# A change to a kernel

A Trainium2 kernel in raw Bass. Each change is traced through the code before it is run; then its result is given, and at the end why.

## The inputs

From the reference program:

~~~python
D_MODEL = 2048
BATCH = 1
SEQ = 256
DEPTH = 1
CHUNK = 64
HEAD_DIM = 64
N_HEADS_SWA = 16
N_KV_SWA = 4
N_HEADS_FOX = 16
WINDOW = 128
WINDOW_CHUNKS = WINDOW // CHUNK
Q_BLOCK = 128
ROPE_THETA = 10000.0
D_FF = 5632
CONV_W = 3
EPS = 1e-5
NEG_INF = -1e30
MIX_WIDTH = (N_HEADS_SWA + N_HEADS_FOX) * HEAD_DIM
SWA_Q = N_HEADS_SWA * HEAD_DIM
SWA_KV = N_KV_SWA * HEAD_DIM
FOX_W = N_HEADS_FOX * HEAD_DIM
IN_SPLITS = (SWA_Q, SWA_KV, SWA_KV, FOX_W, FOX_W, FOX_W, N_HEADS_FOX)
IN_WIDTH = SWA_Q + 2 * SWA_KV + 3 * FOX_W + N_HEADS_FOX
kernel_name = "hymba_swa_sink_fox_convffn"
_drawn_inputs = setup_inputs
def setup_inputs(seed: int = 0) -> dict:
    key = jax.random.key(seed)
    ks = jax.random.split(key, 14)
    f32 = jnp.float32
    x = jax.random.normal(ks[0], (BATCH, SEQ, D_MODEL), f32)
    norm_mix = 1.0 + 0.02 * jax.random.normal(ks[1], (DEPTH, D_MODEL), f32)
    w_in = jax.random.normal(ks[2], (DEPTH, D_MODEL, IN_WIDTH), f32) * D_MODEL ** -0.5
    sinks = 0.5 * jax.random.normal(ks[3], (DEPTH, N_HEADS_SWA), f32)
    b_f = jax.random.uniform(ks[4], (DEPTH, N_HEADS_FOX), f32, 1.0, 5.0)
    w_o = jax.random.normal(ks[5], (DEPTH, MIX_WIDTH, D_MODEL), f32) * MIX_WIDTH ** -0.5
    norm_ffn = 1.0 + 0.02 * jax.random.normal(ks[6], (DEPTH, D_MODEL), f32)
    w_up = jax.random.normal(ks[7], (DEPTH, D_MODEL, 2 * D_FF), f32) * D_MODEL ** -0.5
    conv_w = jax.random.normal(ks[8], (DEPTH, CONV_W, 2 * D_FF), f32) * CONV_W ** -0.5
    conv_b = 0.01 * jax.random.normal(ks[9], (DEPTH, 2 * D_FF), f32)
    w_down = jax.random.normal(ks[10], (DEPTH, D_FF, D_MODEL), f32) * D_FF ** -0.5
    norm_final = 1.0 + 0.02 * jax.random.normal(ks[11], (D_MODEL,), f32)
    return {"x": x, "norm_mix": norm_mix, "w_in": w_in, "sinks": sinks, "b_f": b_f,
            "w_o": w_o, "norm_ffn": norm_ffn, "w_up": w_up, "conv_w": conv_w,
            "conv_b": conv_b, "w_down": w_down, "norm_final": norm_final}
def setup_inputs(seed=0):
    import zlib
    import numpy as np
    out = dict(_drawn_inputs(seed))
    spreads = {}
    factors = {'norm_mix': 5.78, 'sinks': 8.0, 'norm_ffn': 3.85, 'conv_b': 8.0, 'norm_final': 2.909}
    for name, (base, spread) in spreads.items():
        noise = np.random.default_rng([zlib.crc32(name.encode()), seed]).standard_normal(out[name].shape)
        drawn = base * np.exp(spread * noise) if base else spread * noise
        out[name] = __import__('jax').numpy.asarray(drawn.astype(out[name].dtype))
    for name, factor in factors.items():
        out[name] = (out[name] * factor).astype(out[name].dtype)
    return out
~~~

## The kernel

This version passes the check below. Parts that the changes do not touch are left out, as marked.

~~~python
import numpy as np
import concourse.bass as bass
from concourse import mybir
from contextlib import ExitStack
F32 = mybir.dt.float32
R32 = mybir.dt.float32r
ALU = mybir.AluOpType
ACT = mybir.ActivationFunctionType
AX = mybir.AxisListType
P = 128
D = 2048
S = 256
KB = D // P
MT = S // P
HD = 64
NKV = 4
NH = 16
F = 5632
FB = F // P
EPS = 1e-5
QSCALE = HD ** -0.5
COL_QA, COL_KA, COL_VA = 0, 1024, 1280
COL_QF, COL_KF, COL_VF, COL_F = 1536, 2560, 3584, 4608
RING = 4
WARM = 9
WARM_AGAIN = 6
LEAD = 3
TILE = 1024
VA_COLS = 256 + NH
SLOT = 4 * VA_COLS
QUADS = 4
UP_PAIRS = FB // 4
QUAD_STEPS = 8
UP_DVE_STEPS = 10
GROUPS = D // 512
DOWN_TILES = FB // 2
T_QUAD = 8
QUAD_TILES = 16
VALUE_TILES = tuple(range(12, 16))
T_WO = T_QUAD + QUADS * QUAD_TILES
PAIRS = KB // 2
# ... lines 42 to 48 stand in the diff
SUMS_AFTER = ((9, 10, 11, 13, 14, 15, 17, 18, 19, 20), (4, 5, 7, 8, 9, 10, 12, 13, 14, 15))
EXTRA = 2
COMBINE = {0: (0,), 1: (1, 2), 2: (3,), 3: (4,)}
A11, A21, A12, A22 = (0, 0), (0, 1), (1, 0), (1, 1)
S2, S4, S3, S1 = range(4)
def down_plan():
    plan = []
    for g in range(2):
        for i, (half, kt) in enumerate((half, kt) for half in range(2) for kt in PLAIN_KT):
            plan.append((g, "plain", half, kt))
            if i in SUMS_AFTER[g]:
                plan += [(g, "sums", part, SUM_KT[SUMS_AFTER[g].index(i)]) for part in range(4)]
    return plan
DOWN = down_plan()
DOWN_END = len(DOWN)
T_END = T_DOWN + DOWN_END
GROUP_END = [max(t for t, d in enumerate(DOWN) if d[0] == g) + 1 for g in range(2)]
SUMS_END = [max(t for t, d in enumerate(DOWN) if d[0] == g and d[1] == "sums") + 1 for g in range(2)]
def sums_index(t):
    return sum(1 for d in DOWN[:t] if d[1] == "sums" and d[2] == 0)
def raw_slot(t):
    return t % RING if t < 4 * RING else (t - 3 * RING) % (RING + EXTRA)
def raw_before(t):
    return [s for s in range(t) if raw_slot(s) == raw_slot(t)]
def slot_loads(t):
    slot = raw_slot(t)
    return (T_DOWN // RING * 16 + (32 if slot % 2 == 0 else 0) if slot < RING else 0) + 16 * (len(raw_before(t)) + 1)
TSUMS = 2 * len(SUM_KT)
TSUM_TURNS = TSUMS // 2
TURN_DMAS = 10
assert TSUMS % 2 == 0
def turn_tile(turn, k):
    first, last = T_WO + 8, T_DOWN - 2
    return first + (turn * TURN_DMAS + k) * (last - first) // (TSUM_TURNS * TURN_DMAS)
WO_ORDER = [(0, 0), (0, 1), (0, 2), (0, 4), (0, 5), (0, 6), (1, 0), (1, 1), (1, 2), (1, 4),
            (1, 5), (0, 3), (0, 7), (1, 6), (1, 3), (1, 7)] + [(n, p) for n in (2, 3) for p in range(PAIRS)]
WO_LAST = [max(s for s, (g, _) in enumerate(WO_ORDER) if g == n) for n in range(GROUPS)]
WO_FIRST = [min(s for s, (g, _) in enumerate(WO_ORDER) if g == n) for n in range(GROUPS)]
BLOCK = 32
SIDE = P // BLOCK
PARTS_A, PARTS_F, PARTS_Y = 16 * SIDE, 2 * 16 * SIDE, 16 * SIDE
WO_TILES = len(WO_ORDER)
MOVES = {0: (0, 5), 1: (5, 9), 2: (9, 13), 3: (13, SIDE * SIDE)}
SUMS_AHEAD = 6
def step_of(j, v, per, c):
    return j * (2 * per) + (v * per + c)
Y_TURNED = 4
Y_OUT = LEAD + RING
NEXT = QUAD_TILES
PE_SCORES = 13
SOFTMAX = 14
DVE_NORM_A = 15
ACT_EXP = {15: 0, NEXT: 1}
DVE_NORM = {NEXT: 0, NEXT + 1: 1}
TURN_A = NEXT
TURN = {NEXT + 1: 0, NEXT + 2: 1}
# ... lines 105 to 134 left out
def program(nc, x, norm_mix, w_in, sinks, b_f, w_o, norm_ffn, w_up, conv_w, conv_b, w_down, norm_final,
            ident_c, tri_c, mask_b_c, cos_c, sin_c, out):
    ctx = ExitStack()
    with ctx:
# ... lines 139 to 147 left out
        nat = sb("nat", [P, MT, D])
# ... lines 149 to 210 left out
        gfin = sb("gfin", [P, D])
# ... lines 212 to 223 left out
        z_gain = sb("z_gain", [P, MT, 512])
# ... lines 225 to 241 left out
        d_id, d_nrm, d_cnv, d_cst, d_tab, d_gf, d_out = (sem(n) for n in (
            "d_id", "d_nrm", "d_cnv", "d_cst", "d_tab", "d_gf", "d_out"))
# ... lines 244 to 269 left out
        z_s, zsq_s, z_tot, z_root, z_rms, fin_a, fin_d, part_s, last_s = (sem(n) for n in (
            "z_s", "zsq_s", "z_tot", "z_root", "z_rms", "fin_a", "fin_d", "part_s", "last_s"))
# ... lines 272 to 293 left out
        rows = flat[:, D:D + 5 * P].rearrange("p (j n) -> p j n", j=5)
# ... lines 295 to 306 left out
        ss3 = small[:, 8:16].rearrange("p (m g) -> p m g", m=2)
        part3 = small[:, 16:18]
        root3 = small[:, 18:20]
        r3 = small[:, 20:22]
# ... lines 311 to 321 left out
        def _(sp):
            def load_x(c):
                for m in range(MT):
                    sp.dma_start(nat[:, m, c * 512:(c + 1) * 512],
                                 x[0, m * P:(m + 1) * P, c * 512:(c + 1) * 512]).then_inc(d_x[c], 16)
            def load(t, slot, dst, src):
                sp.wait_ge(lo_done, t - (RING - 1))
                sp.dma_start(dst, src).then_inc(d_w[slot], 16)
            def blocks_out(part, q, landed):
                c0, n = quarters[part]
                sp.wait_ge(pt_s, q * 3 + (part + 1))
                for a in range(SIDE):
                    sp.dma_start(flat[:, c0 + a * n * BLOCK:c0 + (a + 1) * n * BLOCK],
                                 prob_t[a * BLOCK:(a + 1) * BLOCK, c0:c0 + n * P].rearrange("p (b x) -> p b x", b=SIDE)).then_inc(landed, 16)
# ... lines 336 to 345 left out
            for kt in range(4):
                va_slot, ka_slot = 2 * kt % RING, (2 * kt + 1) % RING
                if kt == 0:
                    load_x(0)
                    sp.dma_start(rows[0:KB, 0], norm_mix.rearrange("a (b p) -> (a b) p", p=P)).then_inc(d_nrm, 16)
                if 2 * kt >= RING:
                    sp.wait_ge(lo_done, 2 * kt - (RING - 1))
                sp.dma_start(with_gates(raw, va_slot)[:, :, 0:256], win[kt][:, :, COL_VA:COL_VA + 256]).then_inc(d_w[va_slot], 16)
                sp.dma_start(with_gates(raw, va_slot)[:, :, 256:VA_COLS], win[kt][:, :, COL_F:COL_F + NH]).then_inc(d_w[va_slot], 16)
                if 2 * kt >= RING:
                    sp.wait_ge(lo_done, 2 * kt + 1 - (RING - 1))
                sp.dma_start(narrow(raw, ka_slot), win[kt][:, :, COL_KA:COL_KA + 256]).then_inc(d_w[ka_slot], 16)
                if kt < 3:
                    load_x(kt + 1)
            for dst, src in ((cos_t[:], cos_c), (sin_t[:], sin_c), (tri_f[:], tri_c), (mask_b[:], mask_b_c)):
                sp.dma_start(dst, src).then_inc(d_tab, 16)
            def quad(j, attend):
                for n, col in enumerate((COL_QA, COL_KF, COL_QF, COL_VF)):
                    load_unit(j, n, j * 256 + col, attend)
                    if n == 2:
                        sp.wait_ge(nft_out, 16)
                        sp.wait_ge(fcum_s, 1)
                        sp.wait_ge(trig_s, 2)
                        sp.dma_start(key_bias[:, bass.ds(j * 4, 4), P:384],
                                     nft_dram[bass.ds(j * 4, 4)].partition_broadcast(P)).then_inc(d_bias, 16)
            quad(0, False)
            with sp.Fori(1, QUADS) as j:
                quad(j, True)
            def y_out(s):
                if s in WO_LAST:
                    n = WO_LAST.index(s)
                    sp.wait_ge(yturn_s, n + 1)
                    for a in range(SIDE):
                        c0 = n % 2 * 1024 + a * 256
                        sp.dma_start(flat[:, c0:c0 + 256],
                                     prob_t[a * BLOCK:(a + 1) * BLOCK, n % 2 * 1024:(n % 2 + 1) * 1024].rearrange(
                                         "p (b x) -> p b x", b=SIDE)).then_inc(d_y[n % 2], 16)
            def up_loads(j, first):
                for v in range(2):
                    for kt in range(UP_TILES):
                        load(step_of(j, v, UP_TILES, T_UP + kt), kt % RING, wide(raw, kt % RING),
                             wup[kt][:, :, bass.ds(j * 512 + v * F, 512)])
                        if first and v == 0:
                            y_out(WO_TILES + kt - Y_OUT)
            for s, (n, pair) in enumerate(WO_ORDER):
                load(T_WO + s, s % RING, wide(raw, s % RING), wo[pair][:, :, n * 512:(n + 1) * 512])
                attention(s + NEXT, QUADS - 1)
                y_out(s - Y_OUT)
            up_loads(0, True)
            with sp.Fori(1, UP_PAIRS) as j:
                up_loads(j, False)
            for t, (g, kind, part, kt) in enumerate(DOWN):
                if t < RING:
                    sp.wait_ge(lo_done, T_DOWN + t - (RING - 1))
                elif raw_before(t):
                    sp.wait_ge(lo_done, T_DOWN + raw_before(t)[-1] + 1)
                else:
                    sp.wait_ge(glo_s, UP_PAIRS)
                dst = down_raw(t)[:, 0:TILE]
                if kind == "plain" or part == 0:
                    sp.dma_start(dst.rearrange("p (c n) -> p c n", c=2),
                                 wdn[kt][:, :, (2 * g + part) * 512:(2 * g + part + 1) * 512]).then_inc(d_w[raw_slot(t)], 16)
                elif part == 1:
                    sp.dma_start(dst[:, 512:TILE], wdn[kt][:, 1, (2 * g + 1) * 512:(2 * g + 2) * 512]).then_inc(d_w[raw_slot(t)], 16)
                else:
                    j = sums_index(t - part)
# ... lines 412 to 427 stand in the diff
            pool.wait_ge(d_x[1], 32)
            for j in range(3):
                pool.dma_start(rows[0:2 * FB, 1 + j], conv_w[0, j].rearrange("(b p) -> b p", p=P)).then_inc(d_cnv, 16)
            pool.dma_start(rows[0:2 * FB, 4], conv_b.rearrange("a (b p) -> (a b) p", p=P)).then_inc(d_cnv, 16)
            for dst, src in ((nsink[:, 0], sinks[0].partition_broadcast(P)), (nsink[:, 1], sinks[0].partition_broadcast(P)), (bf_b[:], b_f[0].partition_broadcast(P))):
                pool.dma_start(dst, src).then_inc(d_cst, 16)
            for c in range(4):
                pool.wait_ge(d_x[c], 32)
            def weights(j):
                g = j // len(SUM_KT)
                return wdn[SUM_KT[j % len(SUM_KT)]], slice(g * TILE, (g + 1) * TILE), slice(g * TILE + 512, (g + 1) * TILE)
            def one_at_a_time(turn, step, i):
                if 5 * turn + step > 0:
                    pool.wait_ge(t_done[i], 16 * (5 * turn + step))
                pool.wait_ge(mm_done, turn_tile(turn, 2 * step + i))
            def sums_ready(turn):
                for i in range(2):
                    pool.wait_ge(t_done[i], 16 * 5 * (turn + 1))
                    if 2 * turn + i > 0:
                        pool.wait_ge(tsum_s, 2 * turn + i)
                    pool.memset(small[:, 94:95], 0.0).then_inc(tsum_s, 1)
            def weight_sums(turn):
                for i in range(2):
                    j = 2 * turn + i
                    w, both, right = weights(j)
                    one_at_a_time(turn, 0, i)
                    pool.dma_start(t13_dram[j], w[:, 0, both]).then_inc(t_done[i], 16)
                for i in range(2):
                    j = 2 * turn + i
                    w, both, right = weights(j)
                    one_at_a_time(turn, 1, i)
                    pool.dma_start(t42_dram[j], w[:, 1, both]).then_inc(t_done[i], 16)
                for i in range(2):
                    j = 2 * turn + i
                    w, both, right = weights(j)
                    one_at_a_time(turn, 2, i)
                    pool.dma_start(t13_dram[j].rearrange("p (c n) -> p c n", c=2), w[:, :, right],
                                   accum_op=ALU.add).then_inc(t_done[i], 16)
                for i in range(2):
                    j = 2 * turn + i
                    one_at_a_time(turn, 3, i)
                    pool.dma_start(t42_dram[j, :, 512:TILE], t13_dram[j, :, 0:512], accum_op=ALU.add).then_inc(t_done[i], 16)
                for i in range(2):
                    j = 2 * turn + i
                    one_at_a_time(turn, 4, i)
                    pool.dma_start(t42_dram[j, :, 0:512], t42_dram[j, :, 512:TILE], accum_op=ALU.add).then_inc(t_done[i], 16)
                sums_ready(turn)
            def copy_group_a(j):
                pool.tensor_copy(kq[:], kta[:, bass.ds(j, 1), :].rearrange("p a n -> p (a n)"))
                pool.tensor_copy(vq, va[:, :, bass.ds(j * HD, HD)])
                pool.tensor_copy(nsq[:].rearrange("p h g e -> p g e h"),
                                 nsink[:, :, bass.ds(j * 4, 4)].rearrange("p g (e h) -> p g e h", h=2)).then_inc(quad_s, 1)
            pool.wait_ge(nft_s, 1)
            pool.dma_start(nft_dram, nft[:]).then_inc(nft_out, 16)
            pool.wait_ge(fcum_s, 1)
# ... lines 483 to 495 left out
            pool.dma_start(gfin[:], norm_final.partition_broadcast(P)).then_inc(d_gf, 16)
        @block.scalar
        def _(act):
# ... lines 499 to 522 left out
            def square(m):
# ... lines 524 to 527 left out
                st.done(act.activation(flat[:, 0:D], nat[:, m, :], ACT.Square, accum_out=ss1[:, m:m + 1]))
# ... lines 529 to 565 left out
            act.activation(root1, ss1, ACT.Sqrt, bias=eps, scale=1.0 / D).then_inc(rms1_root, 1)
# ... lines 567 to 582 left out
            def attention(s, q):
                if s == SOFTMAX:
                    act.wait_ge(maxa_s, q + 1)
                    for i in range(8):
                        act.activation(prob_a[:, i], sc_a[:, i], ACT.Exp, bias=stat_a[:, 0, i:i + 1],
                                       accum_out=stat_a[:, 1, i:i + 1])
                    act.activation(stat_a[:, 3], stat_a[:, 2], ACT.Exp).then_inc(expa_s, 1)
                if s in ACT_EXP:
                    p = ACT_EXP[s]
                    act.wait_ge(negmax_s, q * 2 + (p + 1))
                    for t, (c0, c1) in enumerate(((0, 128), (128, 384))):
                        for h in range(2):
                            pr = prob_f[:, p, h, c0:c1]
                            ins = act.activation(pr, pr, ACT.Exp, bias=stat_f[:, p, 0, 2 * t + h:2 * t + h + 1],
                                                 accum_out=stat_f[:, p, 1, 2 * t + h:2 * t + h + 1])
# ... lines 598 to 654 left out
            def y_squares(n):
                if n > 0:
                    act.wait_ge(ysq_s, MT * n)
                for m in range(MT):
                    act.wait_ge(y_s, 2 * n + m + 1)
                    act.activation(ysq[:, m], nat[:, m, n * 512:(n + 1) * 512], ACT.Square,
                                   accum_out=ss2[:, m, n:n + 1]).then_inc(ysq_s, 1)
# ... lines 662 to 673 left out
            def root_of_squares(s):
                if s == 1:
                    act.wait_ge(y2_tot, 1)
                    act.activation(root2, tot2, ACT.Sqrt, bias=eps, scale=1.0 / D).then_inc(y2_root, 1)
# ... lines 678 to 733 left out
                up_step(j, 0, False)
                up_step(j, 1, False)
            def squares(n):
                if n > 0:
                    act.wait_ge(zsq_s, n)
                for m in range(MT):
                    act.wait_ge(z_s, 2 * n + (m + 5))
                    ins = act.activation(z_gain[:, m], nat[:, m, n * 512:(n + 1) * 512], ACT.Square,
                                         accum_out=ss3[:, m, n:n + 1])
                ins.then_inc(zsq_s, 1)
            def down_hi(t):
                slot = t % RING
                g, kind, part, kt = DOWN[t]
                c0 = 512 if kind == "sums" and part == 1 else 0
                act.wait_ge(d_w[raw_slot(t)], slot_loads(t))
                act.wait_ge(mm_done, T_DOWN + t - (RING - 1))
                act.activation(hi[:, slot, c0:TILE], down_raw(t)[:, c0:TILE], ACT.Copy).then_inc(hi_done, 1)
            def sums_hi(q):
                act.wait_ge(s_fp, 4 * q + 4)
                act.activation(s_hi[:, q], sums[:, 0:384], ACT.Copy)
                act.activation(g_hi[:, 2 * SUM_KT[q], P:2 * P], sums[:, 384:512], ACT.Copy).then_inc(shi_s, 1)
            last_step = (UP_PAIRS - 1, 1)
            half = SIDE * SIDE // 2
            for t in range(DOWN_END):
                if t == 6:
                    act.activation(small[:, 24:25], eps, ACT.Sqrt)
                if t + LEAD < DOWN_END:
                    down_hi(t + LEAD)
                if t < 2:
                    ins = move_blocks(*last_step, t * half // 2, (t + 1) * half // 2, T_DOWN)
                if t == 1:
                    ins.then_inc(moved_s, 1)
                if t == 1:
                    silu_gate(UP_PAIRS - 1)
                if t in (3, 4):
                    conv_first(*last_step, t - 3)
                if t == 9:
                    gated_hi(UP_PAIRS - 1)
                if 0 < t < GROUP_END[0] - SUMS_AHEAD and DOWN[t + SUMS_AHEAD][:3] == (0, "sums", 0):
                    sums_hi(sums_index(t + SUMS_AHEAD))
                for g in range(2):
                    if t == SUMS_END[g]:
                        act.wait_ge(mm_done, T_DOWN + SUMS_END[g])
                        if g == 0:
                            act.wait_ge(slo_s, len(SUM_KT))
                        act.activation(sums_of[g], p1, ACT.Copy).then_inc(first_s, 1)
                if t == SUMS_END[1]:
                    squares(0)
                if t == SUMS_END[1] + 1:
                    squares(1)
                if t == SUMS_END[1] + 3:
                    squares(2)
            act.wait_ge(part_s, 1)
            for m in range(MT):
                if m == 0:
                    act.wait_ge(z_s, 2 * 3 + 5)
# ... lines 790 to 796 stand in the diff
                act.wait_ge(z_rms, m + 4)
                for c0, c1 in zip(OUT_CUTS[0:2], OUT_CUTS[1:3]):
                    act.activation(nat[:, m, c0:c1], nat[:, m, c0:c1], ACT.Copy, scale=r3[:, m:m + 1]).then_inc(fin_a, 1)
            act.wait_ge(fin_a, 4)
            act.dma_start(out[0, P:2 * P, OUT_CUTS[1]:OUT_CUTS[2]], nat[:, 1, OUT_CUTS[1]:OUT_CUTS[2]]).then_inc(d_out, 16)
        @block.vector
        def _(dve):
            st = Steps(dve, dve_step)
            def split_lo(t, slot, paired=False):
                dve.wait_ge(hi_done, t + 1)
                if paired:
                    both = side_by_side(slot)
                    dve.tensor_tensor(both[:, :, 1], narrow(raw, slot), both[:, :, 0].bitcast(F32),
                                      ALU.subtract).then_inc(lo_done, 1)
                    return
                n = SLOT if isinstance(t, int) and t < T_QUAD and t % 2 == 0 else TILE
                dve.tensor_tensor(lo[:, slot, 0:n], raw[:, slot, 0:n], hi[:, slot, 0:n].bitcast(F32),
                                  ALU.subtract).then_inc(lo_done, 1)
            def split_lo_part(t, c):
                if c == 3:
                    dve.wait_ge(hi_done, t + 1)
                else:
                    dve.wait_ge(hi_part, 3 * PARTED.index(t) + c + 1)
                ins = dve.tensor_tensor(with_gates(lo, t)[:, c], with_gates(raw, t)[:, c], with_gates(hi, t)[:, c].bitcast(F32),
                                        ALU.subtract)
                ins.then_inc(lo_done if c == 3 else lo_part, 1)
            def input_lo(c):
                dve.wait_ge(xhi, c + 1)
                dve.scalar_tensor_tensor(act_lo[:, c], x_banks[c][:, 0:S], g1[:, c:c + 1],
                                         act_hi[:, c].bitcast(F32), ALU.mult, ALU.subtract).then_inc(xlo, 1)
            dve.memset(small[:, 92:93], 0.0).then_inc(z_s, 4)
            dve.memset(eps, EPS).then_inc(pad_s, 1)
            dve.wait_ge(cst_c, 1)
            for c in range(4):
                input_lo(c)
                if c % 2 == 1:
                    split_lo_part(0, c - 1)
                    split_lo_part(0, c)
            split_lo(1, 1)
            for c in range(4, 8):
                input_lo(c)
            for c in range(4):
                split_lo_part(2, c)
            split_lo(3, 3)
            split_lo(4, 0)
            for c in range(8, 12):
                input_lo(c)
            split_lo(5, 1)
            dve.wait_ge(d_cst, 48)
            dve.tensor_scalar(nsink[:], nsink[:], -1.0, None, ALU.mult).then_inc(nsink_s, 1)
            split_lo(6, 2)
            for c in range(12, 16):
                input_lo(c)
            split_lo(7, 3)
            dve.wait_ge(rms1_root, 1)
            dve.reciprocal(r1c, root1).then_inc(rms1_done, 1)
            dve.wait_ge(rms1_done, 1)
            dve.wait_ge(d_id, 16)
            for m in range(MT):
                dve.tensor_scalar(diag[:, m], ident[:], r1c[:, m:m + 1], None, ALU.mult).then_inc(diag_done, 1)
# ... lines 857 to 862 left out
            def rope(dst, scale):
                st.done(dve.scalar_tensor_tensor(rope_a[:], rope_a[:], scale,
                                                 cos_r[:].unsqueeze(1).broadcast_to([P, 2, S]), ALU.mult, ALU.mult))
                st.done(dve.tensor_tensor(swap[:], swap[:], sin_r[:].unsqueeze(1).broadcast_to([P, 2, S]), ALU.mult))
# ... lines 867 to 870 left out
            for m in range(MT):
                st.done(dve.scalar_tensor_tensor(fg[:, 0, m], pj[:, m, 256:VA_COLS], r1c[:, m:m + 1],
                                                 bf_b[:], ALU.mult, ALU.add))
            st.wait()
            dve.scalar_tensor_tensor(fg[:, 1], fg[:, 0], -1.0, fg[:, 0], ALU.mult, ALU.max).then_inc(f_abs, 1)
# ... lines 876 to 887 left out
            dve.tensor_tensor(cos_r[:], cos_t[:], r1b[:], ALU.mult).then_inc(trig_s, 1)
            dve.tensor_tensor(sin_r[:], sin_t[:], r1b[:], ALU.mult).then_inc(trig_s, 1)
            dve.wait_ge(trig_s, 2)
            def turn_quarters(part):
                c0, n = quarters[part]
                rows = flat[:, c0:c0 + n * P].rearrange("p (k b i) -> p b k i", k=n, b=SIDE)
                cols = prob_t[:, c0:c0 + n * P].rearrange("p (b k i) -> p b k i", k=n, b=SIDE)
                dve.transpose(cols, rows).then_inc(pt_s, 1)
            def attention(s, q):
# ... lines 897 to 905 left out
                for p in range(2) if s == SOFTMAX else ():
# ... lines 907 to 910 left out
                    for t, (c0, c1) in enumerate(((0, 128), (128, 384))):
                        for h in range(2):
                            i = 2 * p + h
                            ins = dve.scalar_tensor_tensor(prob_f[:, p, h, c0:c1], fox_banks[p][h][:, c0:c1],
                                                           fq[:, t, i:i + 1], bias[:, i, c0:c1], ALU.add, ALU.add)
                    ins.then_inc(read_s, 1)
                    dve.wait_ge(read_s, q * 2 + (p + 1))
                    for t, (c0, c1) in enumerate(((0, 128), (128, 384))):
                        ins = dve.tensor_reduce(stat_f[:, p, 0, 2 * t:2 * t + 2], prob_f[:, p, :, c0:c1], AX.X, ALU.max,
                                                negate=True)
                    ins.then_inc(negmax_s, 1)
                if s == DVE_NORM_A:
# ... lines 923 to 927 left out
                    dve.tensor_tensor(prob_a, prob_a, stat_a[:, 4].unsqueeze(2).broadcast_to([P, 8, P]),
                                      ALU.mult).then_inc(proba_s, 1)
                if s == JOIN_VALUES:
                    dve.wait_ge(evac_a, q + 2)
                    for m in range(MT):
                        ins = dve.scalar_tensor_tensor(vf[:, m], pj[:, 2 + m, 0:S], r1c[:, m:m + 1], vf[:, m], ALU.mult, ALU.add)
# ... lines 934 to 937 left out
                if s in DVE_NORM:
# ... lines 939 to 942 left out
                    for t, (c0, c1) in enumerate(((0, 128), (128, 384))):
                        pr = prob_f[:, p, :, c0:c1]
                        ins = dve.tensor_tensor(pr, pr, stat_f[:, p, 2, 2 * t:2 * t + 2].unsqueeze(2).broadcast_to([P, 2, c1 - c0]),
                                                ALU.mult)
# ... lines 947 to 957 left out
            def quad(j, attend):
                for s in range(QUAD_TILES):
                    if s in (8, 12):
                        pair, dst, scale = (1, kf, 1.0) if s == 8 else (0, qf, QSCALE)
                        join_halves(pair, dst, j * 3 + (3 if s == 8 else 4))
                        dve.scalar_tensor_tensor(dst[:], dst[:], scale, r1b[:].unsqueeze(1).broadcast_to([P, 2, S]), ALU.mult,
                                                 ALU.mult).then_inc(kq_s, 1)
# ... lines 965 to 994 left out
            def make_y(n):
                for m in range(MT):
                    cols = nat[:, m, n * 512:(n + 1) * 512]
                    dve.tensor_tensor(cols, wo_banks[n % 2][m], cols, ALU.add).then_inc(y_s, 1)
            def turn_y(n):
                dve.wait_ge(y_s, 2 * n + 2)
                for m in range(MT):
                    rows = nat[:, m, n * 512:(n + 1) * 512].rearrange("p (k i b) -> p b k i", k=4, b=SIDE)
# ... lines 1003 to 1006 left out
            def y_lo_turned(n):
                for b in range(4):
                    k = 4 * n + b
                    dve.wait_ge(yhi_s, k + 1)
                    dve.scalar_tensor_tensor(act_lo[:, k].rearrange("p (a x) -> p a x", a=SIDE),
                                             y_turned[n % 2][:, b], g2[:, k:k + 1],
                                             act_hi[:, k].rearrange("p (a x) -> p a x", a=SIDE).bitcast(F32),
                                             ALU.mult, ALU.subtract).then_inc(ylo_s, 1)
# ... lines 1015 to 1039 left out
            def scale_rows():
                st.wait()
                for pair in range(2):
                    rows = ub[:, 2 * pair:2 * pair + 2, 2:S + 2]
                    dve.tensor_tensor(rows, rows, r2b[:].unsqueeze(1).broadcast_to([P, 2, S]), ALU.mult).then_inc(u_s, 1)
            def conv_rest(j, v, pair):
                for w in range(2 * pair, 2 * pair + 2):
                    dve.wait_ge(c0_s, step_of(j, v, 4, w + 1))
                    st.done(dve.scalar_tensor_tensor(conv_o[:, v, w], ub[:, w, 1:S + 1], tap(1, j * 4 + (w + v * FB)),
                                                     conv_o[:, v, w], ALU.mult, ALU.add))
                st.wait()
                for w in range(2 * pair, 2 * pair + 2):
                    dve.scalar_tensor_tensor(conv_o[:, v, w], ub[:, w, 0:S], tap(0, j * 4 + (w + v * FB)),
                                             conv_o[:, v, w], ALU.mult, ALU.add).then_inc(conv_s, 1)
            def gate(j):
                dve.wait_ge(silu_s, j + 1)
                dve.wait_ge(conv_s, j * 8 + 8)
                dve.tensor_tensor(conv_o[:, 1], conv_o[:, 0], conv_o[:, 1], ALU.mult).then_inc(gated_s, 1)
# ... lines 1058 to 1097 left out
            def down_lo(t):
                slot = t % RING
                g, kind, part, kt = DOWN[t]
                c0 = 512 if kind == "sums" and part == 1 else 0
                dve.wait_ge(hi_done, T_DOWN + t + 1)
                dve.tensor_tensor(lo[:, slot, c0:TILE], down_raw(t)[:, c0:TILE], hi[:, slot, c0:TILE].bitcast(F32),
                                  ALU.subtract).then_inc(lo_done, 1)
            def add_values(q):
                kt = SUM_KT[q]
                blocks = slice(2 * kt, 2 * kt + 2)
                if q > 0:
                    dve.wait_ge(s_fp, 4 * q)
                dve.wait_ge(glo_s, kt // 2 + 1)
                dve.tensor_tensor(whole[:], g_hi[:, blocks].rearrange("p b n -> p (b n)").bitcast(F32),
                                  g_lo[:, blocks].rearrange("p b n -> p (b n)").bitcast(F32), ALU.add).then_inc(s_fp, 1)
                dve.wait_ge(s_fp, 4 * q + 1)
                if q > 0:
                    dve.wait_ge(slo_s, q)
                dve.tensor_tensor(sums[:, 2 * P:4 * P].rearrange("p (a n) -> p a n", a=2),
                                  whole[:, 0:2 * P].rearrange("p (a n) -> p a n", a=2),
                                  whole[:].rearrange("p (b m n) -> p b m n", b=2, m=2)[:, :, 1], ALU.subtract).then_inc(s_fp, 1)
                dve.wait_ge(s_fp, 4 * q + 2)
                dve.tensor_tensor(sums[:, 0:P], sums[:, 2 * P:3 * P], whole[:, 3 * P:4 * P], ALU.add).then_inc(s_fp, 1)
                dve.wait_ge(s_fp, 4 * q + 3)
                dve.tensor_tensor(sums[:, P:2 * P], whole[:, 2 * P:3 * P], sums[:, 0:P], ALU.subtract).then_inc(s_fp, 1)
            def sums_lo(q):
                dve.wait_ge(shi_s, q + 1)
                dve.tensor_tensor(s_lo[:, q], sums[:, 0:384], s_hi[:, q].bitcast(F32), ALU.subtract)
                dve.tensor_tensor(g_lo[:, 2 * SUM_KT[q], P:2 * P], sums[:, 384:512], g_hi[:, 2 * SUM_KT[q], P:2 * P].bitcast(F32),
                                  ALU.subtract).then_inc(slo_s, 1)
            def combine(g, step):
                whole, sums = wholes[g], sums_of[g]
                c11, c21, c12, c22 = [nat[:, m, (2 * g + n) * 512:(2 * g + n + 1) * 512] for n in range(2) for m in range(2)]
                if step == 0:
                    dve.wait_ge(mm_done, T_DOWN + SUMS_END[g])
                    dve.tensor_tensor(c11, p2, c11, ALU.add).then_inc(comb_s, 1)
                    dve.tensor_tensor(c21, p4, c21, ALU.add).then_inc(comb_s, 1)
                    dve.wait_ge(first_s, g + 1)
                    if g == 0:
                        dve.wait_ge(s_fp, 4 * len(SUM_KT))
                    else:
                        dve.wait_ge(comb_s, 8)
                    dve.tensor_tensor(whole[:], p6, sums[:], ALU.subtract).then_inc(comb_s, 1)
                if step == 1:
                    dve.wait_ge(comb_s, 8 * g + 1)
                    dve.tensor_tensor(c11, c11, sums[:], ALU.add).then_inc(z_s, 1)
                    dve.wait_ge(comb_s, 8 * g + 3)
                    dve.wait_ge(z_s, 4 * g + 5)
                    dve.tensor_tensor(sums[:], whole[:], p7, ALU.subtract).then_inc(comb_s, 1)
                if step == 2:
                    dve.tensor_tensor(c12, c12, whole[:], ALU.add).then_inc(comb_s, 1)
                    dve.wait_ge(comb_s, 8 * g + 4)
                    dve.tensor_tensor(c21, c21, sums[:], ALU.subtract).then_inc(z_s, 1)
                if step == 3:
                    dve.wait_ge(comb_s, 8 * g + 4)
                    dve.tensor_tensor(c22, c22, sums[:], ALU.add).then_inc(comb_s, 1)
                    dve.wait_ge(comb_s, 8 * g + 5)
                    dve.tensor_tensor(c12, p5, c12, ALU.add).then_inc(comb_s, 1)
                if step == 4:
                    dve.wait_ge(comb_s, 8 * g + 6)
                    dve.tensor_tensor(c22, p5, c22, ALU.add).then_inc(comb_s, 1)
# ... lines 1159 to 1170 stand in the diff
                    rows = up_banks[1][a * BLOCK:(a + 1) * BLOCK].rearrange("p m (w b i) -> p m w b i", w=4, b=SIDE)[:, :, :, b]
                    dve.tensor_copy(moved[b * BLOCK:(b + 1) * BLOCK, :, a % 2, a // 2::2].rearrange("p w m i -> p m w i"), rows).then_inc(moved_d, 1)
            half = SIDE * SIDE // 2
            dve.wait_ge(mm_done, T_DOWN)
            for t in range(DOWN_END):
                if t == 2:
                    dve.wait_ge(moved_d, half)
                if t == 2:
                    turn_moved(UP_PAIRS - 1, 1)
                if t > 0 and t + SUMS_AHEAD < GROUP_END[0] and DOWN[t + SUMS_AHEAD][:3] == (0, "sums", 0):
                    add_values(sums_index(t + SUMS_AHEAD))
                if t > 0 and t + SUMS_AHEAD - 1 < GROUP_END[0] and DOWN[t + SUMS_AHEAD - 1][:3] == (0, "sums", 0):
                    sums_lo(sums_index(t + SUMS_AHEAD - 1))
                if t + LEAD < DOWN_END:
                    down_lo(t + LEAD)
                if t < 2:
                    move_blocks(half + t * half // 2, half + (t + 1) * half // 2)
                if t == 2:
                    scale_rows()
                if t in (5, 7):
                    conv_rest(UP_PAIRS - 1, 1, (t - 5) // 2)
                if t == 8:
                    gate(UP_PAIRS - 1)
                if t == 10:
                    gated_lo(UP_PAIRS - 1)
                for g in range(2):
                    for step in COMBINE.get(t - SUMS_END[g], ()):
                        combine(g, step)
                if t == GROUP_END[0]:
                    dve.wait_ge(mm_done, T_DOWN + GROUP_END[0])
                    dve.wait_ge(comb_s, 8)
                    for m in range(MT):
                        make_z(1, m)
                if t == DOWN_END - LAST:
                    dve.wait_ge(mm_done, T_END - LAST)
                    dve.wait_ge(comb_s, 16)
# ... lines 1207 to 1233 stand in the diff
                    dve.tensor_scalar(nat[:, 0, c1:D], z_gain[:, 0], r3[:, 0:1], None, ALU.mult).then_inc(fin_d, 1)
                else:
                    dve.scalar_tensor_tensor(nat[:, 1, c1:D], p8, r3[:, 1:2], gfin[:, c1:D], ALU.mult, ALU.mult).then_inc(fin_d, 1)
        @block.tensor
        def _(pe):
            pe.wait_ge(ones_s, 1)
            def warm(count):
                for n in range(count):
                    pe.matmul(pj[:, 2, 0:P], ones[:], ones[:], start=True, stop=True)
            warm(WARM)
            pe.wait_ge(d_id, 16)
            def turn_x_pair(pr):
                pe.wait_ge(d_x[pr // 2], 32)
                for c in (2 * pr, 2 * pr + 1):
                    if c >= 4:
                        pe.wait_ge(xlo, c - 3)
                    for m in range(MT):
                        ins = pe.transpose(x_banks[c][:, m * P:(m + 1) * P], nat[:, m, c * P:(c + 1) * P], ident[:])
                ins.then_inc(x_t, 1)
            for pr in range(2):
                turn_x_pair(pr)
                if pr == 0:
                    pe.wait_ge(d_nrm, 32)
                    pe.transpose(pj[:, 3, 0:2 * KB], rows[0:2 * KB, 0, :], ident[0:2 * KB, 0:2 * KB]).then_inc(cst_t, 1)
            warm(WARM_AGAIN)
            def mm3(dst, a_hi, a_lo, b_hi, b_lo, start=False):
                pe.matmul(dst, a_hi, b_hi, start=start, stop=False, skip_group_check=True)
                pe.matmul(dst, a_hi, b_lo, start=False, stop=False, skip_group_check=True)
                return pe.matmul(dst, a_lo, b_hi, start=False, stop=True, skip_group_check=True)
            def hi2(dst, a_hi, a_lo, b_hi, start=False):
                pe.matmul(dst, a_hi, b_hi, start=start, stop=False, skip_group_check=True)
                pe.matmul(dst, a_lo, b_hi, start=False, stop=False, skip_group_check=True)
            def lo1(dst, a_hi, b_lo):
                return pe.matmul(dst, a_hi, b_lo, start=False, stop=True, skip_group_check=True)
            def features(t, slot, pair, kt, first):
                wh, wl = narrow(hi, slot), narrow(lo, slot)
                pe.wait_ge(hi_done, t + 1)
                for c in range(4):
                    for b in range(2):
                        pe.matmul(pj[:, 2 * pair + b], wh[:, c, b * P:(b + 1) * P], act_both(4 * kt + c),
                                  start=first and c == 0, stop=False, skip_group_check=True)
                    if c == 0:
                        pe.wait_ge(lo_done, t + 1)
                    for b in range(2):
                        ins = pe.matmul(pj[:, 2 * pair + b, 0:S], wl[:, c, b * P:(b + 1) * P], act_hi[:, 4 * kt + c],
                                        start=False, stop=True, skip_group_check=True)
                ins.then_inc(mm_done, 1)
            def tokens(t, slot, kt, first, scores_ready):
                both = side_by_side(slot)
                pe.wait_ge(hi_done, t + 1)
                for c in range(4):
                    for m in range(MT):
                        pe.matmul(pj[:, 2 + m, 0:S], act_lo[:, 4 * kt + c, m * P:(m + 1) * P], both[:, c, 0],
                                  start=first and c == 0, stop=False, skip_group_check=True)
                pe.wait_ge(lo_done, t + 1)
# ... lines 1289 to 1336 left out
            def scores_a():
                for g, chunks, keys in ((0, (0, 3), (0, 128)), (1, (1, 2), (0, 64))):
                    for p in range(2):
                        for c in range(2):
                            for h in range(2):
                                half, c0 = slice(h * HD, (h + 1) * HD), g * 256 + p * P
                                n = 64 if chunks[c] == 0 else P
                                dst = sc_ps[c * 64:c * 64 + 64, h, c0:c0 + P].rearrange("q (b i) -> q i b", b=SIDE)
# ... lines 1345 to 1349 left out
            def scores_fox(p):
                for c0, q0, n in ((0, 0, 128), (128, 128, 256)):
                    for c in range(2):
                        for h in range(2):
                            half = slice(h * HD, (h + 1) * HD)
                            dst = fox_banks[p][h][c * 64:c * 64 + 64, c0:c0 + n].rearrange("q (m b i) -> q m i b", b=SIDE, i=BLOCK)
                            ins = pe.matmul(dst, qf[half, p, q0 + c * 64:q0 + c * 64 + 64],
                                            kf[half, p, 0:n].rearrange("d (m i b) -> d m i b", b=SIDE, i=BLOCK), start=c0 == 0,
# ... lines 1358 to 1386 left out
            def quad(j, attend):
                for s in range(QUAD_TILES):
# ... lines 1389 to 1413 left out
                    elif s == 1:
                        pe.wait_ge(nlf_s, 2)
                        pe.wait_ge(tri_s, 1)
                        for n, c0, c1 in ((0, 0, S), (1, P, S)):
                            ins = pe.matmul(sc_ps[0:NH, 1, c0:c1], fg[:, 5, n], tri_f[:, 0:c1 - c0], start=n == 0,
# ... lines 1419 to 1598 left out
def kernel(**inputs):
# ... lines 1600 to 1606 left out
    result = nc.dram_tensor("result", (1, S, D), F32, kind="ExternalOutput").ap()
    program(nc, *args, result)
    return run_bass_kernel_spmd(nc, [arrays], core_ids=[0]).results[0]["result"]
~~~

## The check

Each version is built for the chip and then run in the instruction-level simulator with its race detector on. The run must end, and the outputs must be finite and agree with the reference within bounds. A version can fail by a data race, a semaphore race, a deadlock, NaN or inf, wrong values, a read of memory that it has not written, or a refusal by the build. The simulator fills memory that was never written with NaN and refuses most reads of bytes that still belong to an earlier tile. The race detector takes semaphore waits and drains, with what follows from them, as order. Queue order serves between TensorE's matmuls and transposes, except in the row-tile case below; on another engine it does not order a compute instruction's write after an earlier compute instruction's read, whatever the distance. It also counts as data races, when nothing orders them, two engines on one PSUM bank and 32-partition quadrant, reads included; two matmuls from different row tiles of one tiling mode into one bank and quadrant; and two Pool instructions in which different Q7 cores both read or both write the same 16 partitions, the cores being counted from each operand's start partition. A wait on an engine's compute instruction covers its earlier compute instructions. Most reads of SBUF or PSUM bytes last written under another tensor's name are refused, padding included.

## Change 1, to the kernel above

~~~diff
--- before.py
+++ after.py
@@ -42,7 +42,7 @@
 T_UP = T_WO + GROUPS * PAIRS
 UP_TILES = 8
 T_DOWN = T_UP + UP_PAIRS * 2 * UP_TILES
-OUT_CUTS = (0, 448, 896, 1536, D)
+OUT_CUTS = (0, 256, 768, 1024, 1536, D)
 LAST = RING
 SUM_KT = tuple(range(4, 14))
 PLAIN_KT = tuple(kt for kt in range(DOWN_TILES) if kt not in SUM_KT)
@@ -412,16 +412,16 @@
                     sp.wait_ge(tsum_s, j + 1)
                     sp.dma_start(dst, (t13_dram, t42_dram)[part - 2][j]).then_inc(d_w[raw_slot(t)], 16)
             for m in range(MT):
-                for k in (2, 0, 1, 3):
+                for k in (2, 0, 3, 1, 4):
                     if k == 1 and m == 1:
                         continue
                     if k < 2:
                         sp.wait_ge(fin_a, 2 * m + k + 1)
                     else:
-                        sp.wait_ge(fin_d, 2 * m + k - 1)
+                        sp.wait_ge(fin_d, 3 * m + k - 1)
                     cols = slice(OUT_CUTS[k], OUT_CUTS[k + 1])
                     sp.dma_start(out[0, m * P:(m + 1) * P, cols], nat[:, m, cols]).then_inc(d_out, 16)
-            sp.wait_ge(d_out, 128)
+            sp.wait_ge(d_out, 160)
         @block.gpsimd
         def _(pool):
             pool.memset(ones[:], 1.0).then_inc(ones_s, 1)
@@ -790,7 +790,7 @@
                 else:
                     act.wait_ge(last_s, 2)
                 z = (nat[:, 0, 3 * 512:D], p8)[m]
-                act.activation(gfin[:, m * 512:(m + 1) * 512], z, ACT.Square, accum_out=ss3[:, m, 3:4]).then_inc(zsq_s, 1)
+                act.activation(z_gain[:, 1], z, ACT.Square, accum_out=ss3[:, m, 3:4]).then_inc(zsq_s, 1)
                 act.wait_ge(zsq_s, 4 + m)
                 act.activation(root3[:, m:m + 1], ss3[:, m, 3:4], ACT.Sqrt, bias=part3[:, m:m + 1],
                                scale=1.0 / D).then_inc(z_root, 1)
@@ -1159,12 +1159,10 @@
             def make_z(n, m):
                 cols = nat[:, m, n * 512:(n + 1) * 512]
                 dve.tensor_tensor(cols, (p3, p8)[m], cols, ALU.add).then_inc(z_s, 1)
-            def gain(n):
+            def gain(n, m):
                 dve.wait_ge(zsq_s, n + 1)
-                for m in range(MT):
-                    ins = dve.tensor_tensor(nat[:, m, n * 512:(n + 1) * 512], nat[:, m, n * 512:(n + 1) * 512],
-                                            gfin[:, n * 512:(n + 1) * 512], ALU.mult)
-                ins.then_inc(z_rms, 1)
+                return dve.tensor_tensor(nat[:, m, n * 512:(n + 1) * 512], nat[:, m, n * 512:(n + 1) * 512],
+                                         gfin[:, n * 512:(n + 1) * 512], ALU.mult)
             def move_blocks(first, last):
                 for i in range(first, last):
                     a, b = divmod(i, SIDE)
@@ -1207,27 +1205,30 @@
                     dve.tensor_tensor(p8, p8, nat[:, 1, 3 * 512:D], ALU.add).then_inc(seeded_s, 1)
                 if t == SUMS_END[1] + 4:
                     dve.wait_ge(d_gf, 16)
-                    gain(0)
+                    gain(0, 0).then_inc(z_rms, 1)
                 if t == SUMS_END[1] + 5:
-                    gain(1)
+                    gain(1, 0).then_inc(z_rms, 1)
                 if t == SUMS_END[1] + 6:
-                    gain(2)
+                    gain(2, 0).then_inc(z_rms, 1)
                 if t == SUMS_END[1] + 7:
                     dve.tensor_reduce(small[:, 26:28], ss3[:, :, 0:3], AX.X, ALU.add).then_inc(z_tot, 1)
                     dve.wait_ge(z_tot, 1)
                     dve.tensor_scalar(part3, small[:, 26:28], 1.0 / D, EPS, ALU.mult, ALU.add).then_inc(part_s, 1)
             dve.wait_ge(comb_s, 16)
-            c0, c1 = OUT_CUTS[2:4]
             for m in range(MT):
                 if m == 0:
                     dve.wait_ge(last_s, 1)
                     make_z(3, 0)
                     dve.wait_ge(z_s, 2 * 3 + 5)
                     st.done(dve.tensor_tensor(z_gain[:, 0], nat[:, 0, 3 * 512:D], gfin[:, 3 * 512:D], ALU.mult))
+                else:
+                    for n in range(3):
+                        gain(n, 1)
                 dve.wait_ge(z_root, m + 1)
                 dve.reciprocal(r3[:, m:m + 1], root3[:, m:m + 1]).then_inc(z_rms, 1)
                 dve.wait_ge(z_rms, m + 4)
-                dve.tensor_scalar(nat[:, m, c0:c1], nat[:, m, c0:c1], r3[:, m:m + 1], None, ALU.mult).then_inc(fin_d, 1)
+                for c0, c1 in zip(OUT_CUTS[2:4], OUT_CUTS[3:5]):
+                    dve.tensor_scalar(nat[:, m, c0:c1], nat[:, m, c0:c1], r3[:, m:m + 1], None, ALU.mult).then_inc(fin_d, 1)
                 dve.wait_ge(zsq_s, 4 + m)
                 if m == 0:
                     st.wait()
~~~

### Trace

1. The hunks, in order.
 - `OUT_CUTS` becomes (0, 256, 768, 1024, 1536, 2048): five column pieces instead of four.
 - SP's output loop runs k over (2, 0, 3, 1, 4), its `fin_d` threshold becomes `3 * m + k - 1`, and the final `d_out` wait becomes 160.
 - ACT's last squares write `z_gain[:, 1]` instead of `gfin[:, m*512:(m+1)*512]`.
 - `gain(n)` becomes `gain(n, m)`, handles one row block, and returns its instruction.
 - The early calls become `gain(0..2, 0).then_inc(z_rms, 1)`. The tail gains three `gain(n, 1)` when m is 1, and the single `tensor_scalar` becomes two, over zipped cuts.

2. Column coverage.
 - ACT runs `zip(OUT_CUTS[0:2], OUT_CUTS[1:3])`: (0,256) and (256,768).
 - DVE runs `zip(OUT_CUTS[2:4], OUT_CUTS[3:5])`: (768,1024) and (1024,1536).
 - The later lines use `c1:D`. The removed assignment `c0, c1 = OUT_CUTS[2:4]` gave c1 = 1536; the loop variable now ends at 1536 in each trip of m. `z_gain[:, 0]` and `p8` are 512 wide and match 1536:2048. Each of the 2048 columns is scaled once for each m.

3. Output semaphores.
 - `fin_d`: per m, two increments in the inner loop and one at `c1:D`, so 1, 2, 3 for m=0 and 4, 5, 6 for m=1. SP waits for k=2, 3, 4 at 1, 2, 3 and then 4, 5, 6. Every threshold names the right piece.
 - `fin_a`: ACT makes 1, 2 for m=0 and 3, 4 for m=1. SP waits 1 (m=0,k=0), 2 (m=0,k=1) and 3 (m=1,k=0). It skips k=1, m=1, which ACT itself sends: `out[0, P:2 * P, OUT_CUTS[1]:OUT_CUTS[2]]` = 256:768 after `act.wait_ge(fin_a, 4)`.
 - `d_out`: SP issues 5 + 4 DMAs and ACT 1, so 10 × 16 = 160. Two queues share this semaphore. The DMA page warns that a partial count shows nothing about which bytes landed, but the only printed wait takes the full sum, which needs all ten.
 - SP waits in the order fin_d 1, fin_a 1, fin_d 2, fin_a 2, fin_d 3, and none of the producing lines depends on SP's output, so no cycle forms here.

4. `z_rms`. Its increments are gain(0,0), gain(1,0), gain(2,0) at 1 to 3, the m=0 reciprocal at 4 and the m=1 reciprocal at 5. ACT and DVE wait `m + 4`: 4 and 5. One engine makes them all, in order. The counts agree with the former ones.

5. Does a wait cover the moved `gain(n, 1)`, which carries no increment? DVE order in the m=1 trip is gain(0,1), gain(1,1), gain(2,1), wait `z_root` 2, reciprocal with `z_rms` → 5, wait `z_rms` 5, then the two in-place scalings of `nat[:, 1]`. The wait on the reciprocal covers its earlier DVE instructions, so the reads of `nat[:, 1, 768:1536]` follow the gain writes. ACT also passes `z_rms` 5 before scaling `nat[:, 1, 0:768]`. The DMAs follow `fin_a` or `fin_d`. These accesses are ordered.

6. Can the late gain collide with earlier readers of `nat[:, 1, 0:1536]`? The readers include ACT's `squares(n)` and DVE's own `combine` and `make_z(1, m)`. `gain` keeps `dve.wait_ge(zsq_s, n + 1)`, and `squares(n)` increments on its m=1 instruction after waiting `z_s` at `2 * n + (m + 5)`. Those z_s producers are the final additions into those columns. Both the ACT read and the DVE write before it are therefore complete. Between squares and the late gain, printed DVE lines touch row block 1 only through `nat[:, 1, 3 * 512:D]`, which is disjoint. The three gains touch disjoint 512-column pieces.

7. `gfin`. The late gain reads `gfin[:, 0:1536]`. The former scratch target would have destroyed columns 0:1024 by then; ACT no longer writes there. The load is covered by `dve.wait_ge(d_gf, 16)` before gain(0,0) on the same engine. The last use, `gfin[:, c1:D]`, was never overwritten.

8. `z_gain[:, 1]` as scratch. The writes in time are squares(0), (1), (2) at m=1, then the last squares at m=0 and m=1, all on ACT.
 - Is squares(2) finished before the m=0 write? ACT waits `part_s` 1. DVE gives that after `z_tot`, after gain(2,0) waited `zsq_s` 3, which is squares(2)'s last instruction. Ordered.
 - m=0 to m=1: ACT runs `act.wait_ge(zsq_s, 4)` after the first, so the second cannot overlap it.
 - DVE writes and reads only `z_gain[:, 0]` in the printed lines. The bytes of `[:, 1]` are disjoint, and no printed line reads `z_gain[:, 1]`.
 - Shapes: 512 columns against 512, SBUF output, with input from SBUF or `p8` in PSUM. ScalarE may read PSUM.

9. Removed m=1 half of the early gains: did its instruction order anything for `part3`? `tensor_reduce` reads `ss3[:, :, 0:3]` for both m. gain(2,0) still waits `zsq_s` 3, and that increment sits on the m=1 square, which covers m=0 too. Nothing is lost. For m=0, DVE's scalings and ACT's reads of `nat[:, 0, 0:1536]` pass `z_rms` 4, beyond the gains at 1 to 3.

10. The m=0 tail. `z_gain[:, 0]` is written by the `st.done` instruction before the scalings, and `st.wait()` follows before `nat[:, 0, c1:D]` is written. That covers the earlier read of `nat[:, 0, 3 * 512:D]`; ACT's read of it is covered by `dve.wait_ge(zsq_s, 4)`. `z_gain[:, 0]` against ACT's earlier squares is covered by the `zsq_s` 3 wait. Unchanged and sound.

11. PSUM `p8`. ACT's square at m=1 reads it; DVE reads it after `zsq_s` 5 (and `z_root` 2 before that). The new gains run while ACT may read `p8`, but use SBUF only. No bank is shared.

12. Deadlock and values. The late gains need only `zsq_s` 1 to 3, long reached. ACT's m=1 square waits `last_s` 2, whose producer is not printed and not touched; the gains do not feed it. Values: row block 1 columns 0:1536 become z × gain × r; columns 1536:2048 become p8 × r × gain. Both equal the former arithmetic. r for each m still comes from `part3` and `ss3[:, m, 3:4]`.

13. Weighing. No fault appears. The riskiest new access is the unsignalled in-place `gain(n, 1)` on `nat[:, 1]`, closed by `dve.wait_ge(z_rms, m + 4)` and ACT's wait of the same value. Next is the `z_gain[:, 1]` scratch, closed by `part_s` and `zsq_s`. Unprinted lines could hold another user of `z_gain`, but nothing printed points to one. The forecast is a pass.

Verdict before the run: it passes the check (chance of passing: 91 in 100).

### Result

The version passed the check. It also gave the right result on a Trainium2 chip.

## Why change 1 passed

A near version failed with a data race:

~~~text
RaceCondition: Single-core race (core 0)
WRITE(gfin_98) without proper synchronization with prior op READ(gfin_98) which is DVE instruction #1021, but this WRITE is only synchronized with DVE instructions through #1016.
Prior Instruction I-4174 : DVE TensorTensor wait:S[zsq_s]>=2 out=[dt.float32@nat_51_set+2560:[[4096, 128], [1, 512]]] in=[dt.float32@nat_51_set+2560:[[4096, 128], [1, 512]], dt.float32@gfin_98_set+512:[[2048, 128], [1, 512]]] op=AluOpType.mult 
[cut]
~~~

From that version to this one:

~~~diff
--- before.py
+++ after.py
@@ -791,5 +791,5 @@
                     act.wait_ge(last_s, 2)
                 z = (nat[:, 0, 3 * 512:D], p8)[m]
-                act.activation(gfin[:, m * 512:(m + 1) * 512], z, ACT.Square, accum_out=ss3[:, m, 3:4]).then_inc(zsq_s, 1)
+                act.activation(z_gain[:, 1], z, ACT.Square, accum_out=ss3[:, m, 3:4]).then_inc(zsq_s, 1)
                 act.wait_ge(zsq_s, 4 + m)
                 act.activation(root3[:, m:m + 1], ss3[:, m, 3:4], ACT.Sqrt, bias=part3[:, m:m + 1],
~~~

The fragile place is `gfin`. In the starting kernel both row blocks were multiplied by the early `gain(n)`, so every read of `gfin` in columns 0:1536 came before `part_s`. ACT's `act.wait_ge(part_s, 1)` therefore made `gfin` free as scratch for the last squares.

Moving `gain(n, 1)` into the tail puts three reads after `part_s`. ACT's m=1 square waits for `last_s` 2 and follows `z_rms` 4. No printed wait there reaches the late gains, whose next increment is `z_rms` 5.

The message shows this. The prior read has `zsq_s`>=2, `nat` at 2560 = 2048 + 512 and `gfin` at 512, which is `gain(1, 1)`. The unordered write is likely the m=1 square into `gfin[:, 512:1024]`. The m=0 square would also have overwritten `gfin[:, 0:512]` before `gain(0, 1)` read it, giving wrong values (not run separately).

The line that keeps this version right is `act.activation(z_gain[:, 1], z, ACT.Square, ...)`. `z_gain[:, 1]` is used under that name only by ACT in the printed lines, ordered by `part_s` and `act.wait_ge(zsq_s, 4 + m)`. The deciding rule, that a write needs a semaphore path from an earlier read on another engine, comes from the check and the message.

The trace in hindsight. The forecast was right. Step 7 decided it, with step 8 for the new scratch. One overstatement in step 7: the old target "would have destroyed columns 0:1024 by then". Only 0:512 is certain, since the m=0 square precedes `z_root` 1; the write to 512:1024 at m=1 is unordered with `gain(1, 1)`, which is the race reported. The counts hold: `fin_d` 1 to 6, `fin_a` 1 to 4, ten output DMAs for 160, `z_rms` 1 to 5. Step 12 left the producer of `last_s` unseen, and step 13 left open an unprinted user of `z_gain`; the pass shows neither trips the checker.

To carry over. When reads of a buffer are moved later, list every write that reuses the buffer as scratch and check that the wait which freed it still follows the moved reads; otherwise the scratch needs other bytes, or its write a wait that covers the moved reads.
